# A change to a kernel

A Trainium2 kernel in raw Bass. Each change is traced through the code before it is run; then its result is given, and at the end why.

## The inputs

From the reference program:

~~~python
D_MODEL = 1024
BATCH = 1
SEQ = 1024
DEPTH = 1
DEC_BATCH = 8
DEC_SEQ = 4
PAST_LEN = 8192
PAGE_SIZE = 128
BRANCH_WIDTH = D_MODEL // 2
N_BRANCHES = 3
CONV_A_WIDTH = 31
CONV_A_GROUPS = 8
SGU_CHUNK = 128
SGU_HEADS = 8
CONV_C_WIDTH = 3
N_GROUPS = 4
EXPERTS_PER_GROUP = 8
N_EXPERTS = N_GROUPS * EXPERTS_PER_GROUP
TOP_K = 2
D_FF_EXPERT = D_MODEL // 2
MOE_BLOCK = 128
IN_COLS = 7 * BRANCH_WIDTH + N_BRANCHES * D_MODEL
EPS = 1e-6
kernel_name = "hybrid_conv_sgu_shortconv_hmoe_step"
_drawn_inputs = setup_inputs
def setup_inputs(seed: int = 0) -> dict:
    key = jax.random.key(seed)
    k = jax.random.split(key, 30)
    L, D, W, E, F = DEPTH, D_MODEL, BRANCH_WIDTH, N_EXPERTS, D_FF_EXPERT
    f32 = jnp.float32
    def nrm(i, shape, s):
        return jax.random.normal(k[i], shape, f32) * s
    return {
        "x_prompt": nrm(0, (BATCH, SEQ, D), 1.0),
        "x_sample": nrm(1, (DEC_BATCH, DEC_SEQ, D), 1.0),
        "c_prompt": nrm(2, (BATCH, D), 1.0),
        "c_sample": nrm(3, (DEC_BATCH, D), 1.0),
        "state_conv_a": nrm(4, (L, DEC_BATCH, CONV_A_WIDTH - 1, W), 0.5),
        "state_conv_c": nrm(5, (L, DEC_BATCH, CONV_C_WIDTH - 1, W), 1.0),
        "norm1_g": 1.0 + nrm(6, (L, D), 0.02),
        "norm2_g": 1.0 + nrm(7, (L, D), 0.02),
        "w_ada": nrm(8, (L, D, 6 * D), 0.3 * D ** -0.5),
        "b_ada": nrm(9, (L, 6 * D), 0.02),
        "w_in": nrm(10, (L, D, IN_COLS), D ** -0.5),
        "a_dw_w": nrm(11, (L, CONV_A_WIDTH, W), CONV_A_WIDTH ** -0.5),
        "a_dw_b": nrm(12, (L, W), 0.02),
        "a_norm_g": 1.0 + nrm(13, (L, W), 0.02),
        "a_norm_b": nrm(14, (L, W), 0.02),
        "b_norm_g": 1.0 + nrm(15, (L, W), 0.02),
        "b_norm_b": nrm(16, (L, W), 0.02),
        "b_spatial_w": nrm(17, (L, SGU_HEADS, SGU_CHUNK, SGU_CHUNK), SGU_CHUNK ** -0.5),
        "b_spatial_b": 1.0 + nrm(18, (L, SGU_HEADS, SGU_CHUNK), 0.02),
        "c_conv_w": nrm(19, (L, CONV_C_WIDTH, W), CONV_C_WIDTH ** -0.5),
        "w_branch": nrm(20, (L, N_BRANCHES, W, D), W ** -0.5),
        "w_out": nrm(21, (L, D, D), D ** -0.5),
        "w_router_g": nrm(22, (L, D, N_GROUPS), D ** -0.5),
        "b_router_g": nrm(23, (L, N_GROUPS), 0.01),
        "w_router_e": nrm(24, (L, D, E), D ** -0.5),
        "b_router_e": nrm(25, (L, E), 0.01),
        "w1": nrm(26, (L, E, D, F), D ** -0.5),
        "w3": nrm(27, (L, E, D, F), D ** -0.5),
        "w2": nrm(28, (L, E, F, D), F ** -0.5),
        "final_norm_g": 1.0 + nrm(29, (D,), 0.02),
    }
def setup_inputs(seed=0):
    import zlib
    import numpy as np
    out = dict(_drawn_inputs(seed))
    spreads = {}
    factors = {'norm2_g': 6.913,
     'a_dw_b': 8.0,
     'a_norm_g': 8.0,
     'a_norm_b': 8.0,
     'b_norm_g': 2.907,
     'b_norm_b': 2.8,
     'b_spatial_b': 8.0,
     'b_router_g': 8.0,
     'b_router_e': 8.0,
     'final_norm_g': 2.92}
    for name, (base, spread) in spreads.items():
        noise = np.random.default_rng([zlib.crc32(name.encode()), seed]).standard_normal(out[name].shape)
        drawn = base * np.exp(spread * noise) if base else spread * noise
        out[name] = __import__('jax').numpy.asarray(drawn.astype(out[name].dtype))
    for name, factor in factors.items():
        out[name] = (out[name] * factor).astype(out[name].dtype)
    return out
~~~

## The kernel

This version passes the check below. Parts that the changes do not touch are left out, as marked.

~~~python
import numpy as np
import concourse.bass as bass
from concourse import mybir
from contextlib import ExitStack
F32 = mybir.dt.float32
F32R = mybir.dt.float32r
BF16 = mybir.dt.bfloat16
I32 = mybir.dt.int32
U32 = mybir.dt.uint32
ALU = mybir.AluOpType
ACT = mybir.ActivationFunctionType
AX = mybir.AxisListType
P = 128
D = 1024
KD = D // P
# ... lines 16 to 20 left out
PT = HALF // P
# ... lines 22 to 39 left out
RN = 13
HN = 6
NB = NE + 1
XS = (9, 10, 11, 12, 0, 1)
A0, C0, B0 = 0, 2 * CW, 5 * CW
GC0 = B0 + 2 * CW
GB0 = GC0 + 2 * KD
# ... lines 47 to 53 stand in the diff
NPAR = KA + KC + 3 + NS * HC
PAR_B, PAR_G, PAR_S, PAR_H = KA + KC, KA + KC + 1, KA + KC + 2, KA + KC + 3
N_PAR = 25
N_RT = 14
N_CONST = 17
COL = dict(a_val=0, a_gt=W, b_u=2 * W, b_v=3 * W, c_b=4 * W, c_c=5 * W, c_h=6 * W, gates=7 * W)
def build(nc, x_prompt, x_sample, c_prompt, c_sample, state_conv_a, state_conv_c, norm1_g, norm2_g,
# ... lines 61 to 65 left out
    with ctx:
        def sem(name):
            return ctx.enter_context(nc.semaphore(name))
# ... lines 69 to 77 left out
        def at(name, shape, dt, offset):
            n = int(np.prod(shape[1:])) * size_of[dt]
            return nc.alloc_sbuf_tensor_at(name, shape, dt, offset=offset), offset + (n + 31) // 32 * 32
# ... lines 81 to 83 left out
        TG = [HALF, HALF + SMP]
        TM = TG[1]
# ... lines 86 to 97 left out
        trif = sb("trif", [NE, NE])
        onef = sb("onef", [NE, P])
        h_at = top[0]
        h_hi = sb("h_hi", [P, KD, TM], F32R)
        h_lo = sb("h_lo", [P, KD, TM], F32R)
        act0_at = top[0]
# ... lines 104 to 114 stand in the diff
        xres, xres_end = at("xres", [P, PT + 1, D], F32, ures_at)
        top[0] = max(top[0], xres_end)
        w_lo = [at(f"w_lo{s}", [P, KD, P], F32R, top[0] + s * KD * P * 4)[0] for s in range(WS)]
        w_raw = [sb(f"w_raw{s}", [P, KD, P]) for s in range(WS)]
        whi_at = top[0]
        w_hi = [sb(f"w_hi{s}", [P, KD, P], F32R) for s in range(WS)]
        a_in = sb("a_in", [P, CW, HA + HALF + NS * AS])
        conv = sb("conv", [P, CW, TM])
        sig = sb("sig", [P, TM])
        chb = sb("chb", [P, TM])
        vT_at = top[0]
        vT = sb("vT", [P, TM])
        gq = sb("gq", [P, TM])
        gt_at = top[0]
        gt = sb("gt", [P, TM])
        cv = sb("cv", [P, TM])
        cv_end = top[0]
        p_in = sb("p_in", [P, HC + HALF + NS * CS])
        ot = [sb(f"ot{s}", [P, TM]) for s in range(2)]
        xs2, xs2_end = at("xs2", [P, D], F32, vT_at)
        xs3, xs3_end = at("xs3", [P, D], F32, gt_at)
        assert xs2_end <= gt_at and xs3_end <= cv_end
# ... lines 137 to 155 left out
        ssq2 = sb("ssq2", [P, NT])
        nv = sb("nv", [P, NT])
        ny = sb("ny", [P, NT])
        nt_ = sb("nt_", [P, NT])
        r2y = sb("r2y", [P, NT])
        rw = sb("rw", [P, KD, NR])
# ... lines 162 to 173 stand in the diff
        ada_m, o = at("ada_m", [P, KD, 512], F32, macc_at)
        assert o <= act1_at
        ada_u, o = at("ada_u", [P, KD, 512], F32, ures_at)
        assert o <= xres_end
        crow, o = at("crow", [9, D], F32, act1_at)
        sicT, o = at("sicT", [P, KD, 9], F32, o)
# ... lines 180 to 182 left out
        assert o <= act1_end
# ... lines 184 to 188 left out
        assert o <= xres_end
        wr, wl, whr = [None] * RN, [None] * RN, [None] * HN
        xg, xTh, xTl, ysb = [None] * 2, [None] * 2, [None] * 2, [None] * 2
        def ring(o, lo, hi):
            for i in range(lo, hi):
                wl[i], _ = at(f"wl{i}", [P, 4 * FF], F32R, o)
                wr[i], o = at(f"wr{i}", [P, 4 * FF], F32, o)
# ... lines 196 to 202 stand in the diff
        xg[0], o = at("xg0", [P, D], F32, o)
        gap_at = o
        assert o <= whi_at
        x1a, _ = at("x1a", [P, NT - 1, D], F32, whi_at)
        o = ring(whi_at, 5, 9)
        xg[1], o = at("xg1", [P, D], F32, o)
# ... lines 209 to 220 left out
        assert o <= whi_at
# ... lines 222 to 225 left out
        assert ohr_end <= top[0]
# ... lines 227 to 229 left out
        assert o <= whi_at
# ... lines 231 to 259 left out
        assert top[0] <= nc.sbuf_usable_end, top[0] - nc.sbuf_usable_end
# ... lines 261 to 266 left out
        w_in_sem = [sem(f"w_in{s}") for s in range(WS)]
# ... lines 268 to 276 left out
        z_free = [sem(f"z_free{s}") for s in range(2)]
        whi_ok, wlo_ok = sem("whi_ok"), sem("wlo_ok")
        item_mm = sem("item_mm")
        x_sq, x_n = sem("x_sq"), sem("x_n")
        hhi_ok, hlo_ok = sem("hhi_ok"), sem("hlo_ok")
        chi_ok, clo_ok = sem("chi_ok"), sem("clo_ok")
        gt_ok, gs_ok, gq_ok = sem("gt_ok"), sem("gs_ok"), sem("gq_ok")
        vT_ok, vn_ok, v_out = sem("vT_ok"), sem("vn_ok"), sem("v_out")
        bb_ok, bhi_ok, blo_ok = sem("bb_ok"), sem("bhi_ok"), sem("blo_ok")
# ... lines 286 to 292 stand in the diff
        h2_last = [sem(f"h2_last{s}") for s in range(2)]
        ab_in, abs_in = sem("ab_in"), sem("abs_in")
        h2_ok, h2_out, x1_out = sem("h2_ok"), sem("h2_out"), sem("x1_out")
        st_out = sem("st_out")
        block = ctx.enter_context(nc.Block())
        H2 = TM // 2
        def zv(s, g):
            return z[s][:, 0, 0:HALF] if g == 0 else z[s][:, :, 0:H2]
        def tv(ap, g):
            return ap[:, 0:HALF] if g == 0 else ap[:, 0:TM].rearrange("p (b t) -> p b t", b=2)
# ... lines 303 to 310 left out
        def halves(g):
            return [(0, 0, HALF)] if g == 0 else [(0, 0, H2), (1, H2, TM)]
        def seqs(ap):
            return ap.rearrange("p (n t) -> p n t", n=NS)
        def item_no(g, u, s):
            return NI * g + 2 * u + s
        def split_no(g, u, s):
            return NSPLIT * g + 2 * u + s
        def slot_use(g, u):
            return NI // 2 * g + u
        def w_cols(i):
            return CW if GC0 <= i < O0 and i % 2 else KD
# ... lines 323 to 339 left out
        for g in range(2):
            if g:
                for i in range(PT):
                    use(0, "h2T", 0, i), use(1, "lg", 0, i)
# ... lines 344 to 361 left out
        for i in range(PT + 1):
            use(0, "h2T", 1, i), use(1, "lg", 1, i)
# ... lines 364 to 373 left out
        def q_wait_read(eng, *name, more=0):
            s, n = QUSE[name]
            eng.wait_ge(q_free[s], n + 1 + more)
# ... lines 377 to 388 left out
        XN = {(g, t): n for n, (g, t, _) in enumerate(XT)}
# ... lines 390 to 400 left out
        XUSE = {(g, t): sum(1 for gg, tt, _ in XT[:n] if x_slot(gg, tt) == x_slot(g, t)) for n, (g, t, _) in enumerate(XT)}
# ... lines 402 to 410 left out
        m_ld = [sem(f"m_ld{i}") for i in range(RN)]
# ... lines 412 to 420 left out
        assert NT == 9
        f_rows = [P] * (NT - 1) + [SMP]
        CHUNKS = [(0, "up", c) for c in range(4)]
        for b_ in range(1, NB):
            CHUNKS += [(b_, "up", 0), (b_, "up", 1), (b_ - 1, "down", 0), (b_ - 1, "down", 1), (b_, "up", 2), (b_, "up", 3)]
        CHUNKS += [(NB - 1, "down", 0), (NB - 1, "down", 1)]
        NCH = len(CHUNKS)
        def dense_done(eng):
            eng.wait_ge(item_mm, 2 * NI)
# ... lines 430 to 433 left out
            q_wait_read(eng, "lg", 1, PT)
# ... lines 435 to 445 left out
                src = expert_rows(w2, e, KF)[:, 2 * c:2 * c + 2, :]
            eng.dma_start(dst[:].rearrange("p (k f) -> p k f", k=src.shape[1]), src).then_inc(done, 16)
        def moe_sync(sp):
            def load(n, e):
                b, kind, c = CHUNKS[n]
                if n >= RN:
# ... lines 452 to 460 stand in the diff
            sp.wait_ge(tab_sc, 16 * 2 * NT)
            e_more = sp.value_load(xrow[0:1, 1, 0:1], min_val=0, max_val=NE - 1)
            b_more = sp.value_load(xrow[0:1, 2, 0:1], min_val=1, max_val=NBLK - 1)
            sp.dma_start(xcol[:], table[bass.ds(b_more * (P * NE), P * NE), :].rearrange(
                "(r e) o -> r e o", e=NE)[:, bass.ds(e_more, 1), :].rearrange("r e o -> r (e o)"),
                allow_slow_non_contiguous=True).then_inc(o_i, 16)
            for n in range(4 * RN, NCH):
                load(n, CHUNKS[n][0] if CHUNKS[n][0] < NE else e_more)
            sp.wait_ge(m_c, 4 + RN * (NCH // RN - 1) + 1)
# ... lines 470 to 475 left out
            sp.wait_ge(m_c, 8 + RN * (NCH // RN - 1) + 1)
# ... lines 477 to 587 left out
        def moe_tensor(pe):
# ... lines 589 to 615 left out
            q_wait_read(pe, "tb")
            for s in range(2):
                pe.wait_ge(z_free[s], NI)
            def T(b):
                pe.wait_ge(m_xg[b % 2], 16 * (b // 2 + 1))
                step_T(pe, b, b % 2)
            def up(b, c):
# ... lines 623 to 629 left out
                step_up(pe, b % 2, c, whr[n % HN], wl[n % RN])
            def G(b):
                if b == 0:
                    q_wait_read(pe, "list")
# ... lines 634 to 636 left out
            def Y(b):
                pe.wait_ge(m_gl, b + 1)
                pe.wait_ge(m_y, b)
                for c in range(2):
                    n = down_no(b, c)
                    pe.wait_ge(m_lo, n + 1)
                    step_down(pe, c, whr[n % HN], wl[n % RN])
            T(0)
            for b in range(NB):
# ... lines 646 to 649 left out
                if b + 1 < NB:
                    T(b + 1)
# ... lines 652 to 675 left out
        def moe_scalar(act):
            def rows_T(s):
                act.activation(xTh[s][:], q[0][:, :, :].rearrange("p b (k t) -> p (b k) t", t=P), ACT.Copy).then_inc(m_xT, 1)
            def sigm():
                act.activation(hsg[:], z[0][:, 0, :], ACT.Sigmoid).then_inc(m_sg, 1)
            def hidden_T():
                act.activation(gTh[:], q[1][:, 0, :].rearrange("p (k t) -> p k t", t=P), ACT.Copy).then_inc(m_gT, 1)
            def result(s):
                act.activation(ysb[s][:], z[1][:, :, :].rearrange("p b c -> p (b c)"), ACT.Copy).then_inc(m_y, 1)
            def high(n):
                if n >= NCH:
                    return
                act.wait_ge(m_ld[n % RN], 16 * (n // RN + 1))
                if n >= HN:
                    act.wait_ge(m_c, n - HN + 1)
                act.activation(whr[n % HN][:], wr[n % RN][:], ACT.Copy).then_inc(m_hi, 1)
# ... lines 692 to 737 left out
            with act.If(n > 0):
                with act.Fori(0, n) as i:
                    act.wait_ge(o_w, i * 96 + 96)
                    act.wait_ge(m_c, i * 6 + NCH)
                    for c in range(4):
                        act.activation(whr[c][:], wr[XS[c]][:], ACT.Copy).then_inc(m_hi, 1)
# ... lines 744 to 747 left out
                    for c in range(2):
                        act.activation(whr[4 + c][:], wr[XS[4 + c]][:], ACT.Copy).then_inc(m_hi, 1)
# ... lines 750 to 755 left out
            for p in range(len(pairs_of) + 1):
                for t in pairs_of[p] if p < len(pairs_of) else ():
                    act.wait_ge(f_in[t], 32)
                    rows = f_rows[t]
                    act.activation(yin[0:rows, t, 0, :], yin[0:rows, t, 0, :], ACT.Copy,
# ... lines 761 to 768 left out
        def moe_vector(dve):
            def tt(out, a, b, op):
                return dve.tensor_tensor(out, a, b, op)
            def rsqrt(y, v, t):
# ... lines 773 to 776 left out
                for _ in range(3):
# ... lines 778 to 799 left out
            tt(gd[:], logit[:, :, 0:NG], m8g[:, :, 0:1].to_broadcast([P, NT, NG]), ALU.subtract)
# ... lines 801 to 807 left out
            dve.tensor_scalar(ohg[:], ohg[:], 1.0, BIG, ALU.subtract, ALU.mult)
# ... lines 809 to 816 left out
            tt(gif[:], m8[:, :, 0], m8[:, :, 1], ALU.subtract).then_inc(rt_m, 1)
# ... lines 818 to 857 left out
            def low(n):
# ... lines 859 to 861 left out
                tt(wl[n % RN][:], wr[n % RN][:], whr[n % HN][:].bitcast(F32), ALU.subtract).then_inc(m_lo, 1)
            def rows_low(s):
                tt(xTl[s][:], q[0][:, :, :].rearrange("p b (k t) -> p (b k) t", t=P), xTh[s][:].bitcast(F32),
                   ALU.subtract).then_inc(m_xl, 1)
# ... lines 866 to 869 left out
            def hidden_low():
                tt(gTl[:], q[1][:, 0, :].rearrange("p (k t) -> p k t", t=P), gTh[:].bitcast(F32),
                   ALU.subtract).then_inc(m_gl, 1)
# ... lines 873 to 877 left out
            dve.tensor_scalar(posn[:], posn[:], 1.0, None, ALU.subtract)
# ... lines 879 to 896 left out
            dve.tensor_scalar(xrow[:, 1, MAXX:MAXX + 1], xrow[:, 0, MAXX:MAXX + 1], 1.0, 0.0, ALU.subtract, ALU.max)
# ... lines 898 to 942 left out
            with dve.If(n > 0):
                with dve.Fori(0, n) as i:
                    dve.wait_ge(o_i, i * 16 + 32)
                    dve.tensor_scalar(xtok[:], xcol[:], TPAD - 1, None, ALU.bitwise_and).then_inc(o_c, 1)
                    for c in range(4):
                        dve.wait_ge(m_hi, i * 6 + (NCH + c + 1))
                        tt(wl[XS[c]][:], wr[XS[c]][:], whr[c][:].bitcast(F32), ALU.subtract).then_inc(m_lo, 1)
# ... lines 950 to 956 left out
                    for c in range(4, 6):
                        dve.wait_ge(m_hi, i * 6 + (NCH + c + 1))
                        tt(wl[XS[c]][:], wr[XS[c]][:], whr[c][:].bitcast(F32), ALU.subtract).then_inc(m_lo, 1)
# ... lines 960 to 987 left out
        def _(sp):
            def load(g, i, src):
                n = NI * g + i
                if n >= WS:
                    sp.wait_ge(item_mm, n - (WS - 1))
                sp.dma_start(w_raw[n % WS][:, 0:w_cols(i), :], src).then_inc(w_in_sem[n % WS], 16)
# ... lines 994 to 1008 left out
            ada_after = {WS - 1: (4, 5), WS + 1: (6,), WS + 3: (7,), WS + 5: (8,), WS + 7: (9,), WS + 10: (10,), WS + 13: (11,)}
            for g in range(2):
                for n in range(GC0):
                    if n < C0:
                        load(g, n, cols_of(("a_gt", "a_val")[n % 2], n // 2))
                    elif n < B0:
                        load(g, n, cols_of(("c_h", "c_c", "c_b")[(n - C0) % 3], (n - C0) // 3))
                    else:
                        load(g, n, cols_of(("b_v", "b_u")[n % 2], (n - B0) // 2))
# ... lines 1018 to 1020 left out
                for b, n0 in ((NB_C, GC0), (NB_B, GB0), (NB_A, GA0)):
                    for i in range(KD):
                        load(g, n0 + 2 * i, cols_of("gates", i + b * KD))
                        load(g, n0 + 2 * i + 1, w_br_v[:, b, :, i * P:(i + 1) * P])
                for j in range(KD):
                    load(g, O0 + j, w_out_v[:, :, j * P:(j + 1) * P])
            moe_sync(sp)
        @block.gpsimd
        def _(pool):
# ... lines 1030 to 1113 left out
            def tail_out(g, t, rows, s=0):
# ... lines 1115 to 1118 left out
                pool.dma_start(h2_dram[bass.ds(r0, rows), :], h2s[s][0:rows, :]
                               ).then_inc(h2_last[s] if g else h2_out, 16)
            for g in range(2):
                if g == 1:
# ... lines 1123 to 1125 left out
                    q_wait_read(pool, "stA")
                    q_wait_read(pool, "stC")
# ... lines 1128 to 1132 left out
                    pool.wait_ge(v_out, 16)
                pool.wait_ge(blo_ok, CW * (g + 1))
                for t, rows in tiles(g):
                    pool.dma_start(xres[0:rows, t, :], x_rows(g, t)).then_inc(xres_in, 16)
                if g == 0:
                    for t in range(PT + 1):
# ... lines 1139 to 1145 stand in the diff
                    pool.wait_ge(alo_ok, 2 * CW)
                    for k, off in enumerate((3, 4)):
                        for n in range(NS):
                            pool.dma_start(xs_s[n * TS:(n + 1) * TS, k * D:(k + 1) * D],
                                           mod_dram[1 + n:2 + n, off * D:(off + 1) * D].to_broadcast([TS, D])
                                           ).then_inc(abs_in, 16)
                q_wait_read(pool, "oT", g, KD - 1)
# ... lines 1153 to 1159 left out
        def _(act):
# ... lines 1161 to 1193 left out
            def h_round(g, t):
                rows = dict(tiles(g))[t]
                q_wait_read(act, "xT", g, t)
                if g and t == 0:
                    act.wait_ge(item_mm, item_no(0, O0 // 2, 0))
                act.activation(h_hi[:, :, t * P:t * P + rows], h_wide(g, t)[:, :, 0:rows], ACT.Copy).then_inc(hhi_ok, 1)
            def w_round(g, i):
                n, kn = NI * g + i, w_cols(i)
# ... lines 1202 to 1209 stand in the diff
            act.activation(parT[:], q[s][:, 0, 0:CW * 64].rearrange("p (c n) -> p c n", n=64)[:, :, 0:NPAR],
                           ACT.Copy).then_inc(q_free[s], 1)
            s = q_wait_ready(act, "n1")
            act.activation(n1T[:], q[s][:, 0, 0:KD], ACT.Copy).then_inc(q_free[s], 1)
            s = q_wait_ready(act, "hist")
            for c in range(CW):
                last = act.activation(
                    a_in[:, c, HA + HALF:].rearrange("p (n t) -> p n t", t=AS)[:, :, 0:HA],
                    q[s][:, c // 2, (c % 2) * 240:(c % 2) * 240 + 240].rearrange("p (n h) -> p n h", h=HA), ACT.Copy)
            last.then_inc(q_free[s], 1)
            s = q_wait_ready(act, "ws")
            act.activation(wsT[:], q[s][:, :, :].rearrange("p b (h t) -> p (b h) t", t=P), ACT.Copy).then_inc(q_free[s], 1)
            q_wait_read(act, "par")
            q_wait_read(act, "ws")
            act.activation(p_hist[:], parT[:, :, PAR_H:NPAR], ACT.Copy).then_inc(aux_ok, 1)
            for i in range(AHEAD):
                w_round(0, i)
            for t in range(PT):
                h_round(0, t)
            def tail_squares(g):
                q_wait_read(act, "oT", g, KD - 1)
                if g:
                    q_wait_read(act, "lg", 0, PT - 1)
                for t, rows in tiles(g):
                    if t:
                        act.wait_ge(x1_sq, PT * g + t)
                    act.activation(junk[0:rows, :], xres[0:rows, t, :], ACT.Square,
                                   accum_out=ssq2[0:rows, t:t + 1]).then_inc(x1_sq, 1)
            def tail_tile(g, t, rows=P):
                s = q_wait_ready(act, "h2T", g, 0, more=t)
                act.activation(h2T[:, :, 0:rows], q[s][:, :, :].rearrange("p b (k t) -> p (b k) t", t=P)[:, :, 0:rows],
                               ACT.Copy).then_inc(q_free[s], 1)
            for g in range(2):
                T = TG[g]
                def a_chunk(i):
                    act.wait_ge(item_mm, item_no(g, i, 0) + 1)
                    if g or first(i):
                        act.wait_ge(z_free[1], slot_use(g, i))
                    act.activation(tv(sig, g), zv(0, g), ACT.Sigmoid).then_inc(z_free[0], 1)
                    ahead(g, A0 + 2 * i)
                    if g:
                        tail_tile(0, i)
                    ahead(g, A0 + 2 * i + 1)
# ... lines 1253 to 1256 left out
                def c_chunk(i):
                    for k in range(3):
                        uk, s = (C0 + 3 * i + k) // 2, (C0 + 3 * i + k) % 2
                        if k == 0:
                            act.wait_ge(item_mm, item_no(g, uk, s) + 1)
                            act.activation(tv(chb, g), zv(s, g), ACT.Copy).then_inc(z_free[s], 1)
                        ahead(g, C0 + 3 * i + k)
                        if k == 2:
                            act.wait_ge(z_free[s], slot_use(g, uk) + 1)
# ... lines 1266 to 1271 stand in the diff
                    n = i * 2 + (2 * CW * g + s)
                    u = i + B0 // 2
                    act.wait_ge(item_mm, item_no(g, u, s) + 1)
                    act.wait_ge(z_free[1 - s], slot_use(g, u) + s)
                    act.activation(tv(gq, g), zv(s, g), ACT.Square).then_inc(gq_ok, 1)
                    act.wait_ge(gt_ok, n + 1)
                    act.activation(gq[:, 0:T], gt[:, 0:T], ACT.Sigmoid, scale=GELU1).then_inc(gs_ok, 1)
                def b_chunk(i):
                    b_item(i, 0)
                    ahead(g, B0 + 2 * i)
                    b_item(i, 1)
                    ahead(g, B0 + 2 * i + 1)
                    s = q_wait_ready(act, "vT", g, 0, more=i)
                    if g:
                        act.activation(v_tok[0:SMP, PT, bass.ds(i * P, P)], q[s][0:SMP, 1, 0:P], ACT.Copy)
                    act.activation(v_tok[:, 0:PT, bass.ds(i * P, P)],
                                   q[s][:, 0, :].rearrange("p (t c) -> p t c", c=P), ACT.Copy).then_inc(q_free[s], 1)
# ... lines 1289 to 1292 left out
                def gate(n0, i):
                    u = i + n0 // 2
                    act.wait_ge(item_mm, item_no(g, u, 0) + 1)
                    act.wait_ge(z_free[1], slot_use(g, u))
                    act.activation(tv(sig, g), zv(0, g), ACT.Sigmoid).then_inc(z_free[0], 1)
                    ahead(g, n0 + 2 * i)
                    ahead(g, n0 + 2 * i + 1)
# ... lines 1300 to 1304 left out
                else:
                    act.wait_ge(h2_out, 16 * PT)
                    q_wait_read(act, "lg", 0, PT - 1)
                act.wait_ge(bb_ok, PT + g * (PT + 1))
                for c in range(CW):
                    act.activation(act1_hi[:, c, 0:T], u_sb[:, c, 0:T], ACT.Copy).then_inc(bhi_ok, 1)
                if g:
                    for k, rows in ((0, HA), (1, HC)):
                        s = q_wait_ready(act, ("stA", "stC")[k])
                        act.activation((p_in, ot[0])[k][0:rows, 0:W], q[s][0:rows, 0, :], ACT.Copy)
                        act.activation((cv, ot[1])[k][0:SMP, 0:W], q[s][0:SMP, 1, :], ACT.Copy).then_inc(q_free[s], 1)
                def squares(cs):
                    for c in cs:
                        q_wait_read(act, "mu", g, c)
                        act.activation(a_in[:, c, 0:T], conv[:, c, 0:T], ACT.Square).then_inc(asq_ok, 1)
                def silus(cs):
                    for c in cs:
                        n = CW * g + c
                        q_wait_read(act, "bc", g, c)
# ... lines 1324 to 1326 left out
                        act.activation(gq[:, 0:T], conv[:, c, 0:T], ACT.Sigmoid, bias=shift, scale=gain)
                        act.activation(gt[:, 0:T], conv[:, c, 0:T], ACT.Identity, bias=shift, scale=gain).then_inc(ay_ok, 1)
                        act.wait_ge(af_ok, n + 1)
                        act.activation(act0_hi[:, c, 0:T], conv[:, c, 0:T], ACT.Copy).then_inc(ahi_ok, 1)
                for i in range(4):
                    gate(GB0, i)
                squares(range(CW))
                gate(GB0, 4)
                gate(GB0, 5)
                silus([0, 1])
# ... lines 1337 to 1344 stand in the diff
                    u = j + O0 // 2
                    act.wait_ge(item_mm, item_no(g, u, s) + 1)
                    if j or g:
                        q_wait_ready(act, "oT", g if j else 0, 2 * j - 2 + s if j else KD - 2 + s)
                    n = j * 2 + (2 * KD + s)
                    g1 = modT[:, n, 0:1] if isinstance(n, int) else \
                        modT[:, bass.ds(n, 1), 0:1].rearrange("p a b -> p (a b)")
# ... lines 1352 to 1357 stand in the diff
                    for s in range(2):
                        if g == 0:
# ... lines 1360 to 1367 stand in the diff
            moe_scalar(act)
        @block.vector
        def _(dve):
            def tt(out, a, b, op):
                return dve.tensor_tensor(out, a, b, op)
            def rsqrt(y, v, t):
# ... lines 1374 to 1377 left out
                for _ in range(3):
# ... lines 1379 to 1382 left out
                    dve.drain()
                    last = dve.scalar_tensor_tensor(y, t, 1.5, y, ALU.add, ALU.mult)
                return last
            def w_low(g, i):
                s, kn = (NI * g + i) % WS, w_cols(i)
                dve.wait_ge(whi_ok, NSPLIT * g + i + 1)
# ... lines 1389 to 1396 stand in the diff
                v, y, tm = (a[0:rows, n:n + 1] for a in (nv, ny, nt_))
                dve.tensor_scalar(v, ssq[0:rows, n:n + 1], 1.0 / D, EPS, ALU.mult, ALU.add)
                rsqrt(y, v, tm)
                dve.drain()
                x = x_stage(g, t)[0:rows, :]
                dve.tensor_scalar(x, x, y, None, ALU.mult).then_inc(x_n, 1)
# ... lines 1403 to 1419 left out
            def x_low(g, t):
                rows = dict(tiles(g))[t]
                dve.wait_ge(hhi_ok, XN[g, t] + 1)
                if g and t == 0:
                    dve.wait_ge(item_mm, item_no(0, O0 // 2, 0))
                tt(h_lo[:, :, t * P:t * P + rows], h_wide(g, t)[:, :, 0:rows],
                   h_hi[:, :, t * P:t * P + rows].bitcast(F32), ALU.subtract).then_inc(hlo_ok, 1)
# ... lines 1427 to 1458 left out
            q_wait_read(dve, "n1")
# ... lines 1460 to 1463 left out
            for i in range(AHEAD):
                w_low(0, i)
# ... lines 1466 to 1472 left out
            def conv_tap(g, c, k):
                wt = parT[:, c, k:k + 1]
                parts = [(conv[:, c, 0:HALF], a_in[:, c, k:k + HALF])]
                if g:
                    parts.append((seqs(conv[:, c, HALF:TM]),
# ... lines 1478 to 1484 left out
            def conv_step(g, n, cs):
                for _ in range(n):
# ... lines 1487 to 1493 left out
            def tail_h2(g, t, rows=P, factors=None):
                scale, shift = factors or (A2, B2)
                if g == 0:
                    if t:
                        dve.wait_ge(h2_out, t * 16)
                        q_wait_ready(dve, "h2T", g, 0, more=t - 1)
                elif t < 2:
                    dve.wait_ge(h2_out, PT * 16)
# ... lines 1502 to 1505 left out
                h = h2s[t % 2 if g else 0][0:rows, :]
# ... lines 1507 to 1510 left out
            def tail_logits(g, t, rows=P):
                s = q_wait_ready(dve, "lg", g, 0, more=t)
# ... lines 1513 to 1522 left out
            for g in range(2):
                T = TG[g]
                def a_chunk(i):
                    ahead(g, A0 + 2 * i)
# ... lines 1527 to 1529 left out
                    dve.wait_ge(z_free[0], slot_use(g, i) + 1)
                    dve.wait_ge(item_mm, item_no(g, i, 1) + 1)
                    dst = chunk(a_in, i)
                    if g:
                        tt(smp_in(dst[:, HA + HALF:], AS, HA), seqs(zsample(s)), seqs(sig[:, HALF:TM]), ALU.mult)
                    for src, t0, t1 in zparts(s, g):
                        last = tt(dst[:, HA + t0:HA + t1], src, sig[:, t0:t1], ALU.mult)
                    last.then_inc(z_free[1], 1)
                    ahead(g, A0 + 2 * i + 1)
# ... lines 1539 to 1543 left out
                if g == 0:
                    dve.wait_ge(consts, N_CONST)
                    q_wait_read(dve, "hist")
# ... lines 1547 to 1562 left out
                def c_chunk(i, taps, cs):
                    i0 = C0 + 3 * i
                    (uh, sh), (uc, sc), (ub, sb_) = (((i0 + k) // 2, (i0 + k) % 2) for k in range(3))
                    ahead(g, i0)
# ... lines 1567 to 1573 left out
                    dve.wait_ge(z_free[sh], slot_use(g, uh) + 1)
                    dve.wait_ge(item_mm, item_no(g, uc, sc) + 1)
                    if g:
                        tt(smp_in(p_in[:, HC + HALF:], CS, HC), seqs(zsample(sc)), seqs(chb[:, HALF:TM]), ALU.mult)
                    for src, t0, t1 in zparts(sc, g):
                        last = tt(p_in[:, HC + t0:HC + t1], src, chb[:, t0:t1], ALU.mult)
                    last.then_inc(z_free[sc], 1)
                    ahead(g, i0 + 1)
# ... lines 1582 to 1586 left out
                    for k in range(KC):
# ... lines 1588 to 1591 left out
                        if g:
                            parts.append((seqs(cv[:, HALF:TM]),
# ... lines 1594 to 1601 left out
                    dve.wait_ge(item_mm, item_no(g, ub, sb_) + 1)
                    tt(tv(cv, g), zv(sb_, g), tv(cv, g), ALU.mult).then_inc(z_free[sb_], 1)
                    ahead(g, i0 + 2)
                    n = i + CW * g
                    dve.wait_ge(chi_ok, n + 1)
                    tt(chunk(act0_lo, i)[:, 0:T], cv[:, 0:T], chunk(act0_hi, i)[:, 0:T].bitcast(F32),
                       ALU.subtract).then_inc(clo_ok, 1)
                for i in range(CW):
                    c_chunk(i, 6 if g == 0 else 5, (0, 1) if i < 2 else (1, 2))
                def b_item(i, s):
# ... lines 1612 to 1623 left out
                    tt(out, tv(gq, g), zv(s, g), ALU.mult).then_inc(z_free[s], 1)
                def b_chunk(i, taps, cs):
# ... lines 1626 to 1628 left out
                    ahead(g, B0 + 2 * i)
                    conv_step(g, taps // 2, cs)
                    b_item(i, 1)
                    ahead(g, B0 + 2 * i + 1)
# ... lines 1633 to 1637 left out
                def gated(b, n0, i):
                    u = i + n0 // 2
                    ahead(g, n0 + 2 * i)
                    dve.wait_ge(z_free[0], slot_use(g, u) + 1)
                    dve.wait_ge(item_mm, item_no(g, u, 1) + 1)
                    m = chunk(macc, i)
                    if b == NB_C:
                        tt(tv(m, g), zv(1, g), tv(sig, g), ALU.mult).then_inc(z_free[1], 1)
                    else:
                        dve.drain()
                        tt(tv(chb, g), zv(1, g), tv(sig, g), ALU.mult).then_inc(z_free[1], 1)
                        dve.drain()
                        last = tt(m[:, 0:T], m[:, 0:T], chb[:, 0:T], ALU.add)
# ... lines 1651 to 1656 stand in the diff
                        dve.bn_stats(bn6[0:rows, t, :], v_tok[0:rows, t, :])
                    dve.drain()
                    for t, rows in tiles(g):
                        dve.bn_aggr(mv[0:rows, t, :], bn6[0:rows, t, :])
                    dve.drain()
                    dve.tensor_scalar(nv[:, 0:nt], mv[:, 0:nt, 1:2].rearrange("p t o -> p (t o)"), EPS, None, ALU.add)
                    rsqrt(ny[:, 0:nt], nv[:, 0:nt], nt_[:, 0:nt])
                def v_norm(ts):
                    vs = [(t, r, v_tok[0:r, t, :]) for t, r in tiles(g) if t in ts]
                    dve.drain()
                    for t, r, v in vs:
                        dve.scalar_tensor_tensor(v, v, mv[0:r, t, 0:1], bn_g[0:r, :], ALU.subtract, ALU.mult)
# ... lines 1669 to 1686 left out
                q_wait_read(dve, "vT", g, CW - 1)
# ... lines 1688 to 1701 left out
                for c in range(CW):
                    dve.wait_ge(bhi_ok, CW * g + c + 1)
                    tt(act1_lo[:, c, 0:T], u_sb[:, c, 0:T], act1_hi[:, c, 0:T].bitcast(F32), ALU.subtract).then_inc(blo_ok, 1)
                def parts_of(c, s):
                    p = [(conv[:, c, 0:HALF], q[s][:, 0, :])]
                    return p + [(conv[:, c, HALF:TM], q[s][:, 1, 0:SMP])] if g else p
                def centre(cs):
                    for c in cs:
                        s = q_wait_ready(dve, "mu", g, c)
                        for x, m in parts_of(c, s):
                            last = tt(x, x, m, ALU.subtract)
# ... lines 1713 to 1728 left out
                def silus(cs):
                    normed(cs[0])
                    for c in cs:
# ... lines 1732 to 1735 left out
                        tt(conv[:, c, 0:T], gq[:, 0:T], gt[:, 0:T], ALU.mult).then_inc(af_ok, 1)
                        dve.wait_ge(ahi_ok, n + 1)
                        tt(act0_lo[:, c, 0:T], conv[:, c, 0:T], act0_hi[:, c, 0:T].bitcast(F32), ALU.subtract).then_inc(alo_ok, 1)
# ... lines 1739 to 1743 left out
                assert all(tap_at[g, c] == KA for c in range(CW))
# ... lines 1745 to 1747 left out
                inverse(range(CW))
                gated(NB_B, GB0, 4)
                gated(NB_B, GB0, 5)
                silus([0, 1])
                gated(NB_B, GB0, 6)
                silus([2, 3])
# ... lines 1754 to 1764 stand in the diff
                    n = j * 2 + (2 * KD + s)
                    g1 = modT[:, n, 1:9] if isinstance(n, int) else modT[:, bass.ds(n, 1), 1:9].rearrange("p a b -> p (a b)")
                    dve.wait_ge(ot_ok, j * 2 + (s + 1))
                    tt(seqs(ot[s][:, HALF:TM]), seqs(zsample(s)), g1.unsqueeze(2).to_broadcast([P, NS, TS]),
                       ALU.mult).then_inc(z_free[s], 1)
                def out_add(j, s):
# ... lines 1771 to 1776 left out
                    tt(x, q[s][:, 0, :].rearrange("p (t c) -> p t c", c=P), x, ALU.add).then_inc(q_free[s], 1)
                for j in range(KD // 2):
                    if g == 0:
                        if j == 0:
                            x_mod(1, PT)
                        for t in (2 * j, 2 * j + 1):
# ... lines 1783 to 1798 stand in the diff
            for t in range(PT):
                tail_h2(1, t)
                if t:
                    tail_logits(1, t - 1)
            dve.wait_ge(abs_in, 16 * 2 * NS)
            scale = xs_s[:, D:2 * D]
# ... lines 1805 to 1809 left out
        def _(pe):
# ... lines 1811 to 1819 left out
            q_wait_read(pe, "sic")
# ... lines 1821 to 1865 left out
            def item(g, i, hi, lo):
                u, s, w, kn = i // 2, i % 2, (NI * g + i) % WS, w_cols(i)
                pe.wait_ge(wlo_ok, NSPLIT * g + i + 1)
                if g or u:
                    pe.wait_ge(z_free[s], slot_use(g, u))
                for b, t0, t1 in halves(g):
                    for k in range(kn):
                        out = z[s][:, b, 0:t1 - t0]
                        pe.matmul(out, w_hi[w][:, k, :], hi[:, k, t0:t1], start=(k == 0), stop=False)
                        pe.matmul(out, w_hi[w][:, k, :], lo[:, k, t0:t1], start=False, stop=False)
                        last = pe.matmul(out, w_lo[w][:, k, :], hi[:, k, t0:t1], start=False, stop=(k == kn - 1))
                last.then_inc(item_mm, 1)
            def h2_transpose(g, t, rows=P):
# ... lines 1879 to 1881 left out
                for k in range(KD):
                    last = transposed(q[s][:, k // 4, (k % 4) * P:(k % 4) * P + rows],
                                      h2s[t % 2 if g else 0][0:rows, k * P:(k + 1) * P])
                last.then_inc(q_ready[s], 1)
            def logits(g, t, rows=P):
                q_wait_read(pe, "h2T", g, 0, more=t)
                s, n0 = QUSE["lg", g, 0]
                pe.wait_ge(q_free[s], n0 + t)
                for k in range(KD):
# ... lines 1891 to 1903 stand in the diff
                pe.wait_ge(z_free[s], slot_use(g, j + O0 // 2) + 1)
                for t, rows in tiles(g):
                    last = transposed(q[s][0:rows, t // PT, (t % PT) * P:(t % PT) * P + P], ot[s][:, t * P:t * P + rows])
                last.then_inc(q_ready[s], 1)
            for g in range(2):
                T = TG[g]
                pe.wait_ge(hlo_ok, PT + g * (PT + 1))
                for i in range(CW):
                    item(g, A0 + 2 * i, h_hi, h_lo)
# ... lines 1913 to 1919 left out
                    item(g, A0 + 2 * i + 1, h_hi, h_lo)
# ... lines 1921 to 1924 left out
                for i in range(3 * CW):
                    item(g, C0 + i, h_hi, h_lo)
                    if g == 0 and i % 3 == 2:
                        ada_piece(8 + i // 3)
                def v_chunk(i):
                    item(g, B0 + 2 * i, h_hi, h_lo)
                    item(g, B0 + 2 * i + 1, h_hi, h_lo)
# ... lines 1932 to 1935 left out
                    pe.wait_ge(z_free[0], slot_use(g, i + B0 // 2) + 1)
# ... lines 1937 to 1941 left out
                def pairs(n0, lo, hi_, xh, xl):
                    for i in range(lo, hi_):
                        item(g, n0 + 2 * i, h_hi, h_lo)
                        item(g, n0 + 2 * i + 1, xh, xl)
# ... lines 1946 to 1971 left out
                def mean(c):
# ... lines 1973 to 1975 left out
                    if g:
                        last = pe.matmul(q[s][:, 1, 0:SMP], blk64[:], conv[:, c, HALF:TM], start=True, stop=True)
# ... lines 1978 to 1995 left out
                item(g, GB0, h_hi, h_lo)
                pe.wait_ge(blo_ok, CW * (g + 1))
                item(g, GB0 + 1, act1_hi, act1_lo)
# ... lines 1999 to 2008 left out
                spread(3)
                pairs(GB0, 6, KD, act1_hi, act1_lo)
                item(g, GA0, h_hi, h_lo)
                pe.wait_ge(alo_ok, CW * (g + 1))
                item(g, GA0 + 1, act0_hi, act0_lo)
                for i in range(1, KD):
# ... lines 2015 to 2021 stand in the diff
                    out_transpose(g, j - 1, 0)
                    out_item(g, j, 0)
                    out_transpose(g, j - 1, 1)
                    out_item(g, j, 1)
                if g:
                    out_transpose(g, KD // 2 - 1, 0)
# ... lines 2028 to 2051 left out
~~~

## The check

Each version is built for the chip and then run in the instruction-level simulator with its race detector on. The run must end, and the outputs must be finite and agree with the reference within bounds. A version can fail by a data race, a semaphore race, a deadlock, NaN or inf, wrong values, a read of memory that it has not written, or a refusal by the build. The simulator fills memory that was never written with NaN and refuses most reads of bytes that still belong to an earlier tile.

## Change 1, to the kernel above

~~~diff
--- before.py
+++ after.py
@@ -47,7 +47,7 @@
 GA0 = GB0 + 2 * KD
 O0 = GA0 + 2 * KD
 NI = O0 + KD
-NSPLIT = O0
+NSPLIT = NI
 WS = 5
 AHEAD = 3
 AS, CS = HA + TS, HC + TS
@@ -104,11 +104,14 @@
         act0_hi = sb("act0_hi", [P, CW, TM], F32R)
         act0_lo = sb("act0_lo", [P, CW, TM], F32R)
         macc_at = top[0]
+        macc_lo, _ = at("macc_lo", [P, KD, TM], F32R, macc_at)
         macc = sb("macc", [P, KD, TM])
         act1_at = top[0]
         act1_hi = sb("act1_hi", [P, CW, TM], F32R)
         act1_lo = sb("act1_lo", [P, CW, TM], F32R)
         act1_end = top[0]
+        macc_hi, o = at("macc_hi", [P, KD, TM], F32R, act1_at)
+        assert o <= act1_end
         ures_at = top[0]
         u_sb = sb("u_sb", [P, CW, TM])
         v_tok = sb("v_tok", [P, PT + 1, W])
@@ -162,12 +165,12 @@
         rb = sb("rb", [P, NR])
         assert top[0] <= nc.sbuf_usable_end, top[0] - nc.sbuf_usable_end
         h2s = [None, None]
-        h2s[0], o = at("h2s0", [P, D], F32, act1_at)
+        h2s[0], o = at("h2s0", [P, D], F32, act0_at)
         h2T, o = at("h2T", [P, KD, P], F32, o)
         A2, o = at("A2", [P, D], F32, o)
         B2, o = at("B2", [P, D], F32, o)
-        assert o <= act1_end, o - act1_end
-        junk, o = at("junk", [P, D], F32, macc_at - 2 * D * 4)
+        assert o <= macc_at, o - macc_at
+        junk, o = at("junk", [P, D], F32, act1_at)
         h2s[1], _ = at("h2s1", [P, D], F32, o)
         ada, o = at("ada", [P, 2, KD, 512], F32, act0_at)
         assert o <= act1_at
@@ -196,7 +199,6 @@
             return o
         o = ring(h_at, 0, 5)
         low_end = o
-        assert o <= macc_at - 2 * D * 4
         for i in range(HN):
             whr[i], o = at(f"whr{i}", [P, 4 * FF], F32R, o)
         o = ring(o, 9, 13)
@@ -286,7 +288,7 @@
         cnv_ok = sem("cnv_ok")
         asq_ok, rs_ok, ay_ok, af_ok, ahi_ok, alo_ok = (
             sem(n) for n in ("asq_ok", "rs_ok", "ay_ok", "af_ok", "ahi_ok", "alo_ok"))
-        macc_ok = sem("macc_ok")
+        macc_ok, mhi_ok, mlo_ok = sem("macc_ok"), sem("mhi_ok"), sem("mlo_ok")
         ot_ok = sem("ot_ok")
         xres_in = sem("xres_in")
         x1_sq = sem("x1_sq")
@@ -452,9 +454,10 @@
                     sp.wait_ge(m_c, n - RN + 1)
                 chunk_dma(sp, wr[n % RN], e, kind, c, m_ld[n % RN])
             sp.wait_ge(item_mm, item_no(1, O0 // 2, 0))
-            for n in range(9):
+            for n in (0, 1, 2, 3, 5, 6, 7, 8):
                 load(n, CHUNKS[n][0])
             dense_done(sp)
+            load(4, CHUNKS[4][0])
             for n in range(9, 4 * RN):
                 load(n, CHUNKS[n][0])
             sp.wait_ge(xrow_ok, 1)
@@ -1139,7 +1142,7 @@
                         x_load(1, t)
                     for s in range(2):
                         pool.wait_ge(mod_out[s], 16 * 6)
-                pool.wait_ge(item_mm, item_no(g, GA0 // 2, 0))
+                pool.wait_ge(item_mm, item_no(g, O0 // 2, 0))
                 pool.dma_start(B2[:], mod_dram[0:1, 3 * D:4 * D].to_broadcast([P, D])).then_inc(ab_in, 16)
                 pool.dma_start(A2[:], mod_dram[0:1, 4 * D:5 * D].to_broadcast([P, D])).then_inc(ab_in, 16)
                 if g:
@@ -1202,8 +1205,9 @@
                 act.wait_ge(w_in_sem[n % WS], n // WS * 16 + 16)
                 act.activation(w_hi[n % WS][:, 0:kn, :], w_raw[n % WS][:, 0:kn, :], ACT.Copy).then_inc(whi_ok, 1)
             def ahead(g, i):
-                if i + AHEAD < NSPLIT:
-                    w_round(g, i + AHEAD)
+                n = NI * g + i + AHEAD
+                if n < 2 * NI:
+                    w_round(n // NI, n % NI)
             for t in range(PT):
                 x_square(0, t)
             s = q_wait_ready(act, "par")
@@ -1266,6 +1270,8 @@
                             act.activation(chunk(act0_hi, i)[:, 0:T], cv[:, 0:T], ACT.Copy).then_inc(chi_ok, 1)
                 if g:
                     act.wait_ge(x1_sq, PT)
+                    act.wait_ge(h2_out, 16 * PT)
+                    q_wait_read(act, "lg", 0, PT - 1)
                 for i in range(CW):
                     c_chunk(i)
                 def b_item(i, s):
@@ -1337,8 +1343,13 @@
                 gate(GB0, 6)
                 silus([2, 3])
                 gate(GB0, 7)
+                def macc_high(i):
+                    act.wait_ge(macc_ok, KD * g + i + 1)
+                    act.activation(macc_hi[:, i, 0:T], macc[:, i, 0:T], ACT.Copy).then_inc(mhi_ok, 1)
                 for i in range(KD):
                     gate(GA0, i)
+                    if i:
+                        macc_high(i - 1)
                     if g == 0 and 1 <= i < PT + 2:
                         x_square(1, i - 1)
                 def out_item(j, s, ready=None):
@@ -1352,6 +1363,7 @@
                     for src, t0, t1 in zparts(s, g):
                         last = act.activation(ot[s][:, t0:t1], src, ACT.Copy, scale=g1)
                     last.then_inc(ot_ok if g else z_free[s], 1)
+                macc_high(KD - 1)
                 if g:
                     act.wait_ge(st_out, 16 * (3 + 2 * NS))
                 for j in range(KD // 2):
@@ -1360,8 +1372,7 @@
                             if 2 * j + s < PT + 1:
                                 h_round(1, 2 * j + s)
                         out_item(j, s)
-                        if g == 0 and 2 * j + s >= KD - AHEAD:
-                            w_round(1, 2 * j + s - (KD - AHEAD))
+                        ahead(g, O0 + 2 * j + s)
             tail_squares(1)
             for t, rows in tiles(1):
                 tail_tile(1, t, rows)
@@ -1389,8 +1400,9 @@
                 tt(w_lo[s][:, 0:kn, :], w_raw[s][:, 0:kn, :], w_hi[s][:, 0:kn, :].bitcast(F32),
                    ALU.subtract).then_inc(wlo_ok, 1)
             def ahead(g, i):
-                if i + AHEAD < NSPLIT:
-                    w_low(g, i + AHEAD)
+                n = NI * g + i + AHEAD
+                if n < 2 * NI:
+                    w_low(n // NI, n % NI)
             def x_norm(g, t):
                 n, rows = XN[g, t], dict(tiles(g))[t]
                 dve.wait_ge(x_sq, n + 1)
@@ -1651,6 +1663,9 @@
                         if b == NB_A:
                             last.then_inc(macc_ok, 1)
                     ahead(g, n0 + 2 * i + 1)
+                def macc_low(i):
+                    dve.wait_ge(mhi_ok, KD * g + i + 1)
+                    tt(macc_lo[:, i, 0:T], macc[:, i, 0:T], macc_hi[:, i, 0:T].bitcast(F32), ALU.subtract).then_inc(mlo_ok, 1)
                 def v_stats():
                     nt = PT + g
                     for t, rows in tiles(g):
@@ -1754,11 +1769,14 @@
                 gated(NB_B, GB0, 7)
                 for i in range(KD):
                     gated(NB_A, GA0, i)
+                    if i:
+                        macc_low(i - 1)
                     if g == 0:
                         if 2 <= i < PT + 3:
                             x_norm(1, i - 2)
                         if i >= 4:
                             x_mod(1, i - 4)
+                macc_low(KD - 1)
                 def out_smp(j, s):
                     if not g:
                         return
@@ -1783,16 +1801,15 @@
                             if t < PT + 1:
                                 x_low(1, t)
                     out_smp(j, 0)
+                    ahead(g, O0 + 2 * j)
                     if j == 0:
                         dve.wait_ge(xres_in, 16 * (PT + g * (PT + 1)))
                     else:
                         out_add(j - 1, 0)
                     out_smp(j, 1)
+                    ahead(g, O0 + 2 * j + 1)
                     if j:
                         out_add(j - 1, 1)
-                if g == 0:
-                    for i in range(AHEAD):
-                        w_low(1, i)
                 out_add(KD // 2 - 1, 0)
                 out_add(KD // 2 - 1, 1)
             tail_start(1)
@@ -1891,13 +1908,20 @@
                     last = pe.matmul(q[s][0:rows, 0, 0:NR], h2T[:, k, 0:rows], rw[:, k, :], start=(k == 0), stop=(k == KD - 1))
                 last.then_inc(q_ready[s], 1)
             def out_item(g, j, s):
-                u, n = j + O0 // 2, item_no(g, j + O0 // 2, s)
-                pe.wait_ge(w_in_sem[n % WS], n // WS * 16 + 16)
-                pe.wait_ge(z_free[s], slot_use(g, u))
+                i = O0 + 2 * j + s
+                if i > O0:
+                    item(g, i, macc_hi, macc_lo)
+                    return
+                w = (NI * g + i) % WS
+                pe.wait_ge(wlo_ok, NSPLIT * g + i + 1)
+                pe.wait_ge(z_free[s], slot_use(g, i // 2))
                 for b, t0, t1 in halves(g):
                     for k in range(KD):
-                        last = pe.matmul(z[s][:, b, 0:t1 - t0], w_raw[n % WS][:, k, :], macc[:, k, t0:t1],
-                                         start=(k == 0), stop=(k == KD - 1))
+                        pe.wait_ge(mlo_ok, KD * g + k + 1)
+                        out = z[s][:, b, 0:t1 - t0]
+                        pe.matmul(out, w_hi[w][:, k, :], macc_hi[:, k, t0:t1], start=(k == 0), stop=False)
+                        pe.matmul(out, w_hi[w][:, k, :], macc_lo[:, k, t0:t1], start=False, stop=False)
+                        last = pe.matmul(out, w_lo[w][:, k, :], macc_hi[:, k, t0:t1], start=False, stop=(k == KD - 1))
                 last.then_inc(item_mm, 1)
             def out_transpose(g, j, s):
                 q_wait_free(pe, "oT", g, 2 * j + s)
@@ -2015,7 +2039,6 @@
                     pairs(GA0, i, i + 1, act0_hi, act0_lo)
                     if g == 0 and 3 <= i < PT + 4:
                         x_transpose(1, i - 3)
-                pe.wait_ge(macc_ok, KD * (g + 1))
                 out_item(g, 0, 0)
                 out_item(g, 0, 1)
                 for j in range(1, KD // 2):
~~~

### Trace

1. The diff, hunk by hunk.
- `NSPLIT` goes from `O0` to `NI`, so output items now count in `whi_ok` and `wlo_ok`.
- `macc_lo` is laid on `macc`, and `macc_hi` on `act1_hi`/`act1_lo`.
- `h2s0`, `h2T`, `A2`, `B2` move to `act0_at`. `junk` and `h2s1` move to `act1_at`. One ring assert goes.
- `mhi_ok` and `mlo_ok` are added.
- `moe_sync` loads chunks 0 to 3 and 5 to 8 early, and chunk 4 after `dense_done`.
- The `A2`/`B2` DMAs wait for the items before `O0` instead of those before `GA0`.
- Both `ahead` functions run on across groups.
- ACT gains waits on `h2_out` and `lg` before the c chunks.
- `macc_high` and `macc_low` are added, and `ahead` enters the output loops.
- PE `out_item` becomes a three-product split that reads `w_hi`, `w_lo`, `macc_hi` and `macc_lo`. The `macc_ok` wait on PE goes.

2. Sizes. TM = 512 + 32 = 544. `h_hi` and `h_lo` take 8*544*4 = 17408 bytes each. The two act0 buffers take 17408 together, as do `macc` and the two act1 buffers. `macc_hi` needs 17408, so its assert holds with equality. The four tail buffers take 4*4096 = 16384, under 17408. `macc_lo` has exactly `macc`'s layout. No capacity grows.

3. Do the semaphore counts of the weights still fit? PE needs `wlo_ok >= NSPLIT*g + i + 1`. ACT and DVE each split items 0 to 2 in the prologue and then one per `ahead`. At gate `GA0`, i = 7, the last call has index O0-1 and splits O0+2. Output item O0 then splits O0+3, and so on. In group 0, indices NI-3 to NI-1 split items 0, 1, 2 of group 1, replacing the two removed blocks. In group 1 the calls stop at n = 2*NI. Counts are NI per group, so the new `NSPLIT` matches.

4. Can the output loop lock? PE issues items O0 and O0+1, whose weights are split during the gates. ACT evacuates O0, then `ahead` splits O0+3. The SP load of O0+3 needs `item_mm >= n-4`, met once item O0-1 is done. ACT `out_item(1, 0)` needs transpose (0, 0), which PE issues before item O0+2. DVE reaches its `ahead` after `out_smp`, whose `ot_ok` comes from the same ACT item. No cycle appears in the printed lines.

5. The macc split. DVE sends `macc_ok` on the last add, ACT waits `KD*g + i + 1` and sends `mhi_ok`, DVE waits for it before overwriting `macc` chunk i with the low part, and PE waits `mlo_ok` before chunk k. Item O0 covers k = 0 to 7, so later items need no further wait. Does `macc_hi` hit live act1 data? `macc_high(0)` follows `gate(GA0, 1)`, which waits for a GA item. MATMULs complete in program order, so all GB readers of act1 are done. This closes. Both results are F32R copies in SBUF, the same form as `act1_hi` and `act1_lo`.

6. The moved tail buffers. `A2` and `B2` are written after `item_mm >= item_no(g, O0//2, 0)`, when all act0 readers have finished. In group 1, act0 is next written by the c chunks. ACT now waits `h2_out >= 64` and the last `lg` read first, and DVE follows through `chi_ok`. `junk` is written after the last `oT` of the group, after the last reader of `macc_hi`. In group 1 ACT waits `x1_sq` before reusing act1.

7. The ring over these regions. `wl[i]` and `wr[i]` share an offset, so a slot is 4*512*4 = 8192 bytes. From `h_at`, slots 0 to 3 cover 0 to 32768, inside `h_hi`/`h_lo` (34816). Slot 4 covers 32768 to 40960 and so touches `h2s0` and `h2T`, now at 34816. It is loaded after `dense_done(sp)`. Part of that function is left out, so its full cover is not shown. The delay of slot 4 is at least consistent with the move.

8. What of slots 5 to 8? `o = ring(whi_at, 5, 9)` puts them at `whi_at`, and `whi_at = top[0]` stands directly before `w_hi = [sb(...)]`. Each `w_hi[s]` is 8*128*4 = 4096 bytes, five make 20480. Slot 5 covers 0 to 8192, which is `w_hi[0]` and `w_hi[1]`. Slot 6 is `w_hi[2]` and `w_hi[3]`. Slot 7 starts on `w_hi[4]`.
When are they written? `sp.wait_ge(item_mm, item_no(1, O0 // 2, 0))` passes with NI + O0 items complete, before any group-1 output item is complete. For n < RN = 13, `load` adds no `m_c` wait. SP therefore issues `chunk_dma` into `wr[5]`, `wr[6]` and `wr[7]` at that point.
Who uses `w_hi` then? Before the change `out_item` read only `w_raw`, so `w_hi` was dead. Now items O0 to O0+7 of group 1 read `w_hi[w][:, k, :]`, and `w_round(1, O0+3)` to `w_round(1, NI-1)` write it. ACT has already put O0 to O0+2 there.

9. Could something else order them? The SP program first issues all the dense `load`s. Its last one, n = 2*NI-1, waits `item_mm >= 2*NI-1-4`, so four more items remain. O0+8 = NI, hence that load waits for NI + (NI-1-4) = NI + O0 + 3 completed items. This corrects the moment in step 8: the expert DMAs start after output items O0 to O0+2 are done, not at NI + O0. Items O0+3 to O0+7 are still open. Those five occupy all five `w_hi` slots. Nothing makes SP wait for their matmuls, nor for ACT's copy of the last weights, which itself needs the dense DMA issued just before. The dense load's completion is awaited by ACT only. The expert DMA and ACT's write of `w_hi` for NI-1, and PE's reads, have no order between them.

10. The removed `macc_ok` wait on PE is replaced by `mlo_ok`, which follows it. The remaining output path uses `w_lo` over `w_raw`, which the early slots 5 to 8 do not touch since they begin at `whi_at`.

11. Weighing. The weights of the last output items can be overwritten by expert chunks 5 to 7, and the accesses are unordered on every schedule. If timing let the bytes change, values would be wrong too, but the detector meets the unordered accesses first. Group 0 shows no earlier fault. The forecast is a data race on `w_hi` against `wr5` to `wr7` in group 1.

Verdict before the run: it fails with a data race (chance of passing: 4 in 100).

### Result

The version failed with a data race.

~~~text
RaceCondition: Single-core race (core 0)
WRITE(wr5_175) without proper synchronization with prior op READ(w_hi0_85) which is DVE instruction #1214, but this WRITE is only synchronized with DVE instructions through #1209. The current op is SDMA packets on HWDGE queue of SP (qSPDynamicHW) engines 0,1,2,3,4,5,6,7,8,9,10,11,12,13,14,15 (#196 on engine 0).
Prior Instruction I-5979 : DVE TensorTensor wait:S[whi_ok]>=166 out=[dt.float32r@w_lo0_75_set:[[1024, 128], [1, 1024]]] in=[dt.float32@w_raw0_80_set:[[1024, 128], [1, 1024]], dt.float32@w_hi0_85_set:[[1024, 128], [1, 1024]]] op=AluOpType.subtract  update:S[wlo_ok]++1
Current Instruction I-613 :  SP DMACopy out=[dt.float32@wr5_175_set:[[2048, 128], [1, 2048]]] in=[dt.float32@in_w1_dram_set+526336:[[4096, 128], [1, 2048]]] queue=qSPDynamicHW mode=Copy oob_is_err=True cce_op=AluOpType.bypass single_packet=False ant_dge_precooked=True  update:S[m_ld5]+=16
~~~

## Trying a fix

Step 9 found this fault: the early expert DMA `wr5` is unordered with late group-1 uses of `w_hi`. The message names DVE's `w_low` read of `w_hi0` at `whi_ok` 166 (item O0+5). Slots 5 to 7 need `dense_done`; slot 8 starts past `w_hi`.

~~~diff
--- before.py
+++ after.py
@@ -455,8 +455,9 @@
                 chunk_dma(sp, wr[n % RN], e, kind, c, m_ld[n % RN])
             sp.wait_ge(item_mm, item_no(1, O0 // 2, 0))
-            for n in (0, 1, 2, 3, 5, 6, 7, 8):
+            for n in (0, 1, 2, 3, 8):
                 load(n, CHUNKS[n][0])
             dense_done(sp)
-            load(4, CHUNKS[4][0])
+            for n in (4, 5, 6, 7):
+                load(n, CHUNKS[n][0])
             for n in range(9, 4 * RN):
                 load(n, CHUNKS[n][0])
~~~

`dense_done` waits for 2*NI items. The last PE reads of `w_hi` come before that count, and PE's `wlo_ok` waits put the DVE reads and ACT writes before it too. Each slot keeps its own `m_ld` count, and ACT needs chunk 4 first anyway, so the delay adds no likely deadlock. The main risk is a second race hidden so far, around the moved tail buffers or in left-out waits. Chance of passing: 85 in 100.

The patched version passed the check.

The run confirms that loading chunks 5 to 7 after `dense_done(sp)` ends the race and that no second fault showed in the simulator; the patched version was not run on a chip. The patch cures the fault and keeps the split of the output product. It gives up the early start of those three loads. That ACT takes chunk 4 first rests on left-out lines. No other printed place needs mending.

## Why change 1 failed

The architecture page of the Trainium skill decides the case: unsynchronised concurrent access to one memory is a real hazard, so the expert DMA needs an order after the engines' last uses of `w_hi`. Before the change `ahead` stopped below `NSPLIT = O0` and `out_item` read only `w_raw`, so SP's wait for NI + O0 = 84 + 76 = 160 items covered the last use of `w_hi`. A chip could take expert weights as output weights; not run.

The trace in hindsight. The forecast was right and its cause is the real one. Steps 8 and 9 decided it: the overlay, then the threshold of 163. Step 9 listed only PE's reads and ACT's write, so it missed DVE's subtract as a reader, though slot and time agree.
Step 8's "SP therefore issues `chunk_dma`" at NI + O0 is false; step 9 gives the right value, 163.
Step 4's "met once item O0-1 is done" names an item one too late: the load of O0+3 waits for `item_mm >= O0-1`, which is met once item O0-2 is done.
Step 9's "so four more items remain" is false: with 163 of 168 items done, five remain, as its own later sentence on items O0+3 to O0+7 says.
Step 7 left slot 4 open on the partly printed `dense_done`. The patched version still loads chunk 4 after it and passes, which settles it for the simulator.

To carry over. When a change gives a buffer later uses, list every later access, by a DMA or an engine, to memory laid over it. Check that each write among them is ordered, directly or through a chain of waits, after the last new read or write on each engine, and each read after the last new write.
